# A change to a kernel

A Trainium2 kernel in Tile. Each change is traced through the code before it is run; then its result is given, and at the end why.

## The inputs

From the reference program:

~~~python
D_MODEL = 1024
BATCH = 1
SEQ = 256
DEPTH = 2
GRID_W = 64
CTX_LEN = 256
EPS = 1e-6
DEEPNORM_ALPHA = (2 * DEPTH) ** 0.25
DEEPNORM_BETA = (8 * DEPTH) ** -0.25
RET_HEADS = 8
RET_DK = 64
RET_DV = 128
RET_CHUNK = 128
RET_W = RET_HEADS * RET_DV
ATT_HEADS = 16
ATT_KV_HEADS = 4
ATT_DH = 64
ATT_W = ATT_HEADS * ATT_DH
Q_BLOCK = 128
ROPE_THETA = 10000.0
CONV_CH = 1024
CONV_K = 31
N_EXPERTS = 64
TOP_K = 8
N_GROUPS = 8
TOPK_GROUPS = 4
D_EXPERT = 256
D_SHARED = 256
ROUTED_SCALE = 2.5
MOE_BLOCK = 128
N_BRANCHES = 3
SPLIT_SIZES = (RET_HEADS * RET_DK, RET_HEADS * RET_DK, RET_W, RET_W,
               ATT_W, ATT_KV_HEADS * ATT_DH, ATT_KV_HEADS * ATT_DH,
               2 * CONV_CH, N_BRANCHES * D_MODEL)
D_IN = sum(SPLIT_SIZES)
kernel_name = 'hybrid_dit_retention_gqa_conformer_moe'
~~~

The reference program's inputs, by name, type and shape:

~~~text
x: float32 [1, 256, 1024]
c: float32 [1, 1024]
ctx: float32 [1, 256, 1024]
c_ctx: float32 [1024]
w_ada: float32 [2, 1024, 6144]
b_ada: float32 [2, 6144]
w_in: float32 [2, 1024, 9728]
ret_decay_logit: float32 [2, 2, 8]
att_q_norm: float32 [2, 64]
att_k_norm: float32 [2, 64]
conv_dw: float32 [2, 31, 1024]
conv_db: float32 [2, 1024]
conv_ln_g: float32 [2, 1024]
conv_ln_b: float32 [2, 1024]
w_ret_o: float32 [2, 1024, 1024]
w_att_o: float32 [2, 1024, 1024]
w_conv_o: float32 [2, 1024, 1024]
w_out: float32 [2, 1024, 1024]
ln1_g: float32 [2, 1024]
ln1_b: float32 [2, 1024]
w_router: float32 [2, 1024, 64]
router_bias: float32 [2, 64]
w_exp_gate: float32 [2, 64, 1024, 256]
w_exp_up: float32 [2, 64, 1024, 256]
w_exp_down: float32 [2, 64, 256, 1024]
w_sh_gate: float32 [2, 1024, 256]
w_sh_up: float32 [2, 1024, 256]
w_sh_down: float32 [2, 256, 1024]
ln2_g: float32 [2, 1024]
ln2_b: float32 [2, 1024]
~~~

## The kernel

This version passes the check below. Parts that the changes do not touch are left out, as marked.

~~~python
import numpy as np
from contextlib import ExitStack, contextmanager
import concourse.bass as bass
import concourse.tile as tile
from concourse import mybir
from concourse.bass import ds
from concourse.hw_specs import get_activation_tables
F32 = mybir.dt.float32
FR = mybir.dt.float32r
BF = mybir.dt.bfloat16
I32 = mybir.dt.int32
AF = mybir.ActivationFunctionType
OP = mybir.AluOpType
AX = mybir.AxisListType
PSUM = bass.MemoryType.PSUM
DRAM = bass.MemoryType.DRAM
D = 1024
T = 256
L = 2
EPS = 1e-6
ALPHA = (2 * L) ** 0.25
NE = 64
BIG = 3.0e38
CONV_BACK, QUERY_BACK = 300, 350
SHARE = {"ret": (1, 1), "att": (2, 2)}
LN_EXP = list(get_activation_tables("")).index("natural_log_exp_and_others")
CAPS = {0: [240, 204, 168, 164, 160, 152, 148, 144, 140, 128, 124, 120, 120, 116, 112, 112, 108, 104, 100, 100, 92, 92, 88,
# ... lines 28 to 32 left out
def spread(caps):
    kind = [(c > 64) + (c > 128) for c in caps]
    return sorted(range(NE), key=lambda s: ((kind[:s].count(kind[s]) + 0.5) / kind.count(kind[s]), s))
def blocks(cap):
    return [cap] if cap <= 128 else [128, cap - 128]
_C = {}
# ... lines 39 to 44 left out
NCONST = _off
S_RQ, S_RK, S_RV, S_RG, S_AQ, S_AK, S_AV, S_CU, S_GT = 0, 2, 4, 8, 12, 16, 17, 18, 26
def body(ctx, tc, A, out, dbg=None):
    nc = tc.nc
    pe, act, dve, pool, sp = nc.tensor, nc.scalar, nc.vector, nc.gpsimd, nc.sync
    def mkpool(name, bufs, space=None):
        kw = {} if space is None else {"space": space}
        return ctx.enter_context(tc.tile_pool(name=name, bufs=bufs, **kw))
# ... lines 53 to 56 left out
    def dump(name, ap):
        if dbg is not None and name in dbg:
            sp.dma_start(dbg[name], ap)
    nchunk = [0]
    def hilo(hi, lo, src, eng=dve):
        act.activation(hi, src, AF.Copy)
        eng.tensor_tensor(lo, src, hi, op=OP.subtract)
# ... lines 64 to 66 left out
    def split_on_pool(every):
        share.append(share[0])
        share[0] = every
        yield
        share[0] = share.pop()
    @contextmanager
    def weight_pool(name, raw, parts, own=False):
        with tc.tile_pool(name=name, bufs=1, reuse_waits="tile") as p:
            WP.append(dict(pool=p, raw=raw, parts=parts, own=own))
            yield
            WP.pop()
    def buffer(kind):
        scopes = [w for w in WP if w["own"]] if kind == "raw" else []
        scopes = scopes or WP
        i = turns[kind] % sum(w[kind] for w in scopes)
        turns[kind] += 1
        for w in scopes:
            if i < w[kind]:
                return w["pool"], w[kind]
            i -= w[kind]
    def load(ap):
        p, n = buffer("raw")
        w = p.tile([128, 2048], F32, name="raw", tag="raw", bufs=n)
        sp.dma_start(w, ap)
        return w
    def piece(w, j, nk):
        p, n = buffer("parts")
        hi, lo = (p.tile([128, 1024], FR, name=z, tag=z, bufs=n) for z in ("whi", "wlo"))
        nchunk[0] += 1
        hilo(hi, lo, w[:, j * 1024:j * 1024 + 1024], pool if share[0] and nchunk[0] % share[0] == 0 else dve)
        return tuple(z.rearrange("p (k n) -> p k n", k=nk) for z in (hi, lo))
    def chunk(ap, nk):
        w = load(ap) if isinstance(ap, bass.AP) else ap
        return [piece(w, j, nk) for j in range(2)]
    def slab(ap):
        return chunk(ap, 4)
    def w_ada(l, j):
        return A["w_ada"][l * 24 + j]
    cv = consts.tile([128, 8, 2], F32, name="cv")
    sp.dma_start(cv, A["cond"].rearrange("p (k n) -> p k n", k=8))
    FIRST = (0, 4, 1, 5, 2, 6, 3, 7)
    ctx.enter_context(weight_pool("weights", 2, 3))
    start = ctx.enter_context(ExitStack())
    start.enter_context(weight_pool("w_start", 6, 0))
    first = [load(w_ada(0, j)) for j in FIRST[:2]]
    cst = consts.tile([128, NCONST], F32, name="cst")
    sp.dma_start(cst, A["consts"])
    bT_ada = consts.tile([128, L, 6, 8], F32, name="bT_ada")
    sp.dma_start(bT_ada.rearrange("p l m k -> p (l m k)"), A["b_ada"])
    first += [load(w_ada(0, j)) for j in FIRST[2:4]]
    rows = []
    for t in range(4):
        rows.append(wk.tile([128, D], F32, name="row", tag="row", bufs=4))
        sp.dma_start(rows[t], A["tokens"][t * 128:t * 128 + 128])
    first += [load(w_ada(0, j)) for j in FIRST[4:]]
    def C(n, p=128):
        o, w = _C[n]
        return cst[:p, o:o + w]
    ident = C("ident")
    mean_d = consts.tile([128, 128], F32, name="mean_d")
    dve.memset(mean_d, 1.0 / D)
    mean_e = consts.tile([128, 128], F32, name="mean_e")
    dve.memset(mean_e, 1.0 / 128)
    ones_b = consts.tile([128, 128], BF, name="ones_b")
    dve.memset(ones_b, 1.0)
    upper_b = consts.tile([128, 128], BF, name="upper_b")
    dve.tensor_scalar(upper_b, C("iota"), C("eid"), None, op0=OP.is_gt)
    eps = consts.tile([128, 1], F32, name="eps")
# ... lines 135 to 139 left out
    def banks(*which):
        mms.append(which)
        yield
        mms.pop()
    def bank(tag="mm", bufs=1):
        if tag == "mm":
            mm_turn[mms[-1]] = i = mm_turn.get(mms[-1], -1) + 1
            tag = f"mm{mms[-1][i % len(mms[-1])]}"
        return ps.tile([128, 512], F32, name=tag, tag=tag, bufs=bufs)
    def mm(o, a, b, start, stop):
        ops = []
        for x, y in zip(a, b):
            ops += [(x[0], y[0]), (x[0], y[1])]
            if len(x) == 2:
                ops.append((x[1], y[0]))
        for i, (l_, r_) in enumerate(ops):
            pe.matmul(o, l_, r_, start=start and i == 0, stop=stop and i == len(ops) - 1)
    def rsqrt_small(P, o, var, n):
        v, a = (P.tile(list(o.shape), F32, name=z, tag="rs_" + z, bufs=2) for z in ("v", "a"))
        dve.tensor_scalar(v, var, n, EPS, op0=OP.mult, op1=OP.add)
        dve.tensor_scalar(o.bitcast(I32), v.bitcast(I32), 1, None, op0=OP.logical_shift_right)
        dve.tensor_scalar(o.bitcast(I32), o.bitcast(I32), -1.0, 1597463007.0, op0=OP.mult, op1=OP.add)
        for _ in range(3):
            dve.tensor_tensor(a, o, o, op=OP.mult)
            dve.scalar_tensor_tensor(a, a, -0.5, v, op0=OP.mult, op1=OP.mult)
            dve.scalar_tensor_tensor(o, a, 1.5, o, op0=OP.add, op1=OP.mult)
    def ln_exp_set():
        tc.keep_in_program_order(act.add_instruction(mybir.InstLoadActFuncSet(
            name=nc.get_next_instruction_name(), engine=mybir.EngineType.Activation, act_func_set_id=LN_EXP, ins=[], outs=[])))
    def rsqrt(o, var, n):
        act.activation(o, var, AF.Ln, bias=eps[:o.shape[0]], scale=n)
        act.activation(o, o, AF.Exp, scale=-0.5)
    act.activation(cv, cv, AF.Silu)
    modrow = dr.tile([L, 6, 16, 128], F32, name="modrow")
    modT = consts.tile([128, L, 6, 8, 2], F32, name="modT")
    for m in (1, 4):
        dve.tensor_scalar(bT_ada[:, :, m], bT_ada[:, :, m], 1.0, None, op0=OP.add)
    lnT = consts.tile([128, L * 4, 8], F32, name="lnT")
    sp.dma_start(lnT, A["lnT"].rearrange("p (i k) -> p i k", k=8))
    hb = consts.tile([128, 16, 512], FR, name="hb")
    def ada(l, chunks, loaded=()):
        done, last = {}, []
        def modulation(j, r):
            m, k0 = j // 4, 2 * (j % 4)
            q = bank("aux", 2)
            for i in range(2):
                pe.transpose(q[:, 2 * i:2 * i + 2], r[:, i * 128:i * 128 + 128], ident[:2, :2])
            dve.tensor_tensor(modT[:, l, m, k0:k0 + 2], q[:, :4].rearrange("p (a b) -> p a b", a=2),
                              bT_ada[:, l, m, k0:k0 + 2, None].to_broadcast([128, 2, 2]), op=OP.add)
            done[m] = done.get(m, 0) + 1
            if m > 1 and done[m] == 4:
                q = bank("aux", 2)
                pe.transpose(q[:16, :128], modT[:, l, m].rearrange("p k w -> p (k w)"), ident)
                s = wk.tile([16, 128], F32, name="modr", tag="modr")
                act.activation(s, q[:16, :128], AF.Copy)
                act.dma_start(modrow[l, m], s)
        for i, j in enumerate(chunks):
            w = loaded[i] if i < len(loaded) else load(w_ada(l, j))
            p = bank()
            r = wk.tile([2, 256], F32, name="adarow", tag="adarow", bufs=4)
            for k in range(8):
                pe.matmul(p[:2, :256], cv[:, k], w[:, k * 256:k * 256 + 256], start=k == 0, stop=k == 7)
            act.activation(r, p[:2, :256], AF.Copy)
            for c in last:
                modulation(*c)
            last = [(j, r)]
        modulation(*last[0])
    def bcast(P, ap, name, bufs=1):
        t = P.tile([128, D], F32, name=name, tag=name, bufs=bufs)
        sp.dma_start(t, ap.to_broadcast([128, D]))
        return t
    def mod_b(P, l, m, who, bufs=1):
        t = P.tile([128, D], F32, name=f"mod{m}", tag=f"mod{m}", bufs=bufs)
        ap = modrow[l:l + 1, m].rearrange("o (k w) c -> o w k c", w=2)[:, who]
        sp.dma_start(t.rearrange("p (k c) -> p k c", c=128), ap.to_broadcast([128, 8, 128]))
        return t
    lg = consts.tile([128, L * 16], F32, name="lg")
    sp.dma_start(lg, A["decay"].to_broadcast([128, L * 16]))
    e_, s_, s2, t_ = (consts.tile([128, L * 16], F32, name=n) for n in ("e_", "s_", "s2", "t_"))
# ... lines 219 to 231 left out
    lgx = consts.tile([128, 3, L * 8], F32, name="lgx")
# ... lines 233 to 237 left out
    h2d = dr.tile([512, D], F32, name="h2d")
    yd = dr.tile([512 + 128, D], F32, name="yd")
    gd = dr.tile([2, 8, 128, 512], F32, name="gd")
    xd = dr.tile([512, D], F32, name="xd")
    x1d = dr.tile([512, D], F32, name="x1d")
    def actt(name):
        return wk.tile([128, 512], F32, name=name, tag="act", bufs=3)
    def pool_of(name, side=None):
        return tc.tile_pool(name=name, bufs=1, reuse_waits="tile", side=side)
    def after_norm(l, m, ln):
        f = wk.tile([128, 2, 8, 2], F32, name="fuse", tag="fuse", bufs=1)
        g, b = (lnT[:, ln + i, :, None].to_broadcast([128, 8, 2]) for i in range(2))
        dve.tensor_tensor(f[:, 0], modT[:, l, m + 1], g, op=OP.mult)
        dve.tensor_tensor(f[:, 1], modT[:, l, m + 1], b, op=OP.mult)
        dve.tensor_tensor(f[:, 1], f[:, 1], modT[:, l, m], op=OP.add)
        return f[:, 0], f[:, 1]
    def enter(x, w, mod, hi, lo, halves=(0, 1)):
        for c in halves:
            p = bank("tr", 2)
            h_ = actt("h_")
            for k in range(4):
                ks = slice(k * 128, k * 128 + 128)
                pe.transpose(p[:, ks], x[:, c * 512 + k * 128:c * 512 + k * 128 + 128], ident)
            for k in range(4):
                ks = slice(k * 128, k * 128 + 128)
                f, b = (z[:, 4 * c + k, w:w + 1] for z in mod)
                act.activation(h_[:, ks], p[:, ks], AF.Identity, bias=b, scale=f)
            hilo(hi[:, 4 * c:4 * c + 4], lo[:, 4 * c:4 * c + 4], h_.rearrange("p (k n) -> p k n", k=4))
    def enter_mix(x, t, mod, halves=(0, 1)):
        ts = slice(t * 128, t * 128 + 128)
        enter(x, t // 2, mod, hb[:, 0:8, ts], hb[:, 8:16, ts], halves)
    def row(name):
        return wk.tile([128, D], F32, name=name, tag="row", bufs=4)
    h4 = lambda z: z.rearrange("p a (h e) -> p a h e", e=64)
    def rope(P, o, src):
        nh = src.shape[2]
        c_ = cosT[:, :, None, :].to_broadcast([128, 2, nh, 32])
        s__ = sinT[:, :, None, :].to_broadcast([128, 2, nh, 32])
        x1, x2 = src[:, :, :, 0:32], src[:, :, :, 32:64]
        for o_, y1, y2, op in ((o[:, :, :, 0:32], c_, s__, OP.subtract), (o[:, :, :, 32:64], s__, c_, OP.add)):
            tmp = P.tile([128, 2, nh, 32], F32, name="rtmp", tag="rtmp", bufs=2)
            dve.tensor_tensor(o_, x1, y1, op=OP.mult)
            dve.tensor_tensor(tmp, x2, y2, op=OP.mult)
            dve.tensor_tensor(o_, o_, tmp, op=op)
    ready = {}
    def mix(l):
        hT = [(hb[:, k], hb[:, 8 + k]) for k in range(8)]
        NQ = 512 if l == 0 else T
        NT = NQ // 128
        NS = NQ // T
        def wi(s):
            return ready.pop((l, s), None) or slab(A["w_in"][l * 38 + s])
        def wo(i, s):
            return slab(A["w_o"][(l * 4 + i) * 4 + s])
        def projT(w, n):
            o = [bank(), bank()]
            for h in range(2):
                for c in range(2):
                    mm(o[c][:, :n], [tuple(z[:, k, c * 128:c * 128 + 128] for z in w[h]) for k in range(4)],
                       [tuple(z[:, :n] for z in hT[4 * h + k]) for k in range(4)], h == 0, h == 1)
            return o
        def proj(w, src, nt):
            o = [bank().rearrange("p (a b) -> p a b", a=2) for _ in range(nt // 2)]
            for t in range(nt):
                for h in range(2):
                    mm(o[t // 2][:, t % 2], [tuple(z[:, t * 128:t * 128 + 128] for z in src[4 * h + k]) for k in range(4)],
                       [tuple(z[:, k] for z in w[h]) for k in range(4)], h == 0, h == 1)
            return o
        merged, early = [], set()
        with pool_of(f"mix{l}") as M:
            def newT():
                return [tuple(M.tile([128, NQ], FR, name="bT", tag="bT", bufs=16) for _ in range(2)) for _ in range(8)]
            def gates(br, s, ahead=False):
                gate = projT(wi(S_GT + br * 4 + s), NQ)
                sg = []
                for i in range(2):
                    sg.append(actt("sg")[:, :NQ])
                    act.activation(sg[i], gate[i][:, :NQ], AF.Copy if ahead else AF.Sigmoid)
                    if ahead:
                        act.dma_start(gd[br, 2 * s + i, :, :NQ], sg[i])
                        early.add((br, s))
                return sg
            def merge(br, bT, between=None):
                for s in range(4):
                    if between and s == 3:
                        between()
                    if (br, s) in early:
                        sg = []
                        for i in range(2):
                            sg.append(actt("sg")[:, :NQ])
                            act.dma_start(sg[i], gd[br, 2 * s + i, :, :NQ])
                            act.activation(sg[i], sg[i], AF.Sigmoid)
                    else:
                        sg = gates(br, s)
                    w = wo(br, s)
                    b = [bank(), bank()]
                    for h in range(2):
                        for c in range(2):
                            mm(b[c][:, :NQ], [tuple(z[:, k, c * 128:c * 128 + 128] for z in w[h]) for k in range(4)],
                               [bT[4 * h + k] for k in range(4)], h == 0, h == 1)
                    for i in range(2):
                        if len(merged) < 8:
                            if i == 0:
                                mg = row("mg")
                            m = mg[:, i * NQ:i * NQ + NQ]
                            dve.tensor_tensor(m, b[i][:, :NQ], sg[i], op=OP.mult)
                            merged.append(m)
                        else:
                            m = merged[2 * s + i]
                            dve.tensor_tensor(sg[i], b[i][:, :NQ], sg[i], op=OP.mult)
                            (dve if br == 1 and s == 3 else pool).tensor_tensor(m, m, sg[i], op=OP.add)
            with pool_of(f"conv{l}") as PC:
                conv_tile, conv_norm, conv_out = conv(l, PC, NQ, NS, lambda t: projT(wi(S_CU + t), NQ), newT)
                with pool_of(f"ret{l}") as P, split_on_pool(SHARE["ret"][l]):
                    bT = newT()
                    for p in retention(l, P, NQ, NS, NT, lambda s, nt: proj(wi(s), hT, nt),
                                       lambda s: projT(wi(s), NQ), bT):
                        conv_tile(2 * p)
                        conv_tile(2 * p + 1)
                    merge(0, bT, conv_norm)
                merge(2, conv_out(newT()))
            with pool_of(f"att{l}") as P, split_on_pool(SHARE["att"][l]):
                bT = newT()
                for p in attention(l, P, NQ, NS, NT, lambda s, nt: proj(wi(s), hT, nt), bT):
                    ada(l, range(8 + 4 * p, 12 + 4 * p))
                    if l == 0:
                        ada(1, FIRST[2 * p:2 * p + 2])
                    gates(1, p, True)
                merge(1, bT)
        return merged
    def stats(x_):
        st = wk.tile([128, 2, 6], F32, name="bst", tag="bst")
        mv = wk.tile([128, 2], F32, name="mv", tag="mv")
        for i in range(2):
            dve.bn_stats(st[:, i], x_[:, i * 512:i * 512 + 512])
        dve.bn_aggr(mv, st)
        return mv
    def root(mv):
        y = wk.tile([128, 1], F32, name="ny", tag="ny")
        rsqrt(y, mv[:, 1:2], 1.0)
        return y
    def normalise(x_, mv, y):
        dve.tensor_scalar(x_, x_, mv[:, 0:1], y, op0=OP.subtract, op1=OP.mult)
    def norm(x_):
        mv = stats(x_)
        v, y, a = (wk.tile([128, 1], F32, name=z, tag=z) for z in ("nv", "ny", "na"))
        dve.tensor_scalar(v, mv[:, 1:2], EPS, None, op0=OP.add)
        dve.tensor_scalar(y.bitcast(I32), v.bitcast(I32), 1, None, op0=OP.logical_shift_right)
        dve.tensor_scalar(y.bitcast(I32), y.bitcast(I32), -1.0, 1597463007.0, op0=OP.mult, op1=OP.add)
        for three in (3.0, 12.0, 768.0):
            dve.scalar_tensor_tensor(a, y, y, v, op0=OP.mult, op1=OP.mult)
            dve.scalar_tensor_tensor(y, a, -three, y, op0=OP.add, op1=OP.mult)
        dve.tensor_scalar(y, y, -1.0 / 8192, None, op0=OP.mult)
        normalise(x_, mv, y)
    def conv(l, P, NQ, NS, proj_t, newT):
        cpk = P.tile([128, 8, 34], F32, name="cpk")
        sp.dma_start(cpk, A["conv"][l].rearrange("p (t n) -> p t n", t=8))
        v = lambda z: z.rearrange("p (s n) -> p s n", s=NS)
        ys = []
        def conv_tile(t):
            pa, pg = proj_t(t)
            sg = actt("sg")[:, :NQ]
            act.activation(sg, pg[:, :NQ], AF.Sigmoid)
            G = P.tile([128, NS, T + 30], F32, name="G", tag="G", bufs=2)
            pool.memset(G[:, :, 0:15], 0.0)
            pool.memset(G[:, :, T + 15:], 0.0)
            dve.tensor_tensor(G[:, :, 15:T + 15], v(pa[:, :NQ]), v(sg), op=OP.mult)
            y = P.tile([128, NQ], F32, name="cy", tag="cy", bufs=8)
            dve.tensor_scalar(v(y), G[:, :, 0:T], cpk[:, t, 0:1], cpk[:, t, 31:32], op0=OP.mult, op1=OP.add)
            with tc.high_priority(offset=-CONV_BACK):
                for j in range(1, 31):
                    dve.scalar_tensor_tensor(v(y), G[:, :, j:j + T], cpk[:, t, j:j + 1], v(y), op0=OP.mult, op1=OP.add)
            ys.append(y)
        def conv_norm():
            def mean_of(zs):
                p = bank("aux", 2)
                pe.matmul(p[:, :NQ], mean_d, zs, start=True, stop=True)
                return p[:, :NQ]
            total, rs = (P.tile([128, NQ], F32, name=n) for n in ("csum", "crs"))
            pool.tensor_tensor(total, ys[0], ys[1], op=OP.add)
            for y in ys[2:]:
                pool.tensor_tensor(total, total, y, op=OP.add)
            mean = mean_of(total)
            for t in range(8):
                dve.tensor_tensor(ys[t], ys[t], mean, op=OP.subtract)
                sq = rs if t == 0 else actt("sq")[:, :NQ]
                act.activation(sq, ys[t], AF.Square)
                if t:
                    dve.tensor_tensor(rs, rs, sq, op=OP.add)
            ln_exp_set()
            rsqrt(rs, mean_of(rs), 1.0)
            for t in range(8):
                dve.tensor_tensor(ys[t], ys[t], rs, op=OP.mult)
                act.activation(ys[t], ys[t], AF.Silu, bias=cpk[:, t, 33:34], scale=cpk[:, t, 32:33])
        def conv_out(bT):
            for t in range(8):
                hilo(bT[t][0], bT[t][1], ys[t])
            return bT
        return conv_tile, conv_norm, conv_out
    def retention(l, P, NQ, NS, NT, proj_r, proj_t, bT):
        delta = C("delta").rearrange("p (j i) -> p j i", j=2)
        def two(name, dt=F32):
            return P.tile([128, 2, T], dt, name=name, tag=name, bufs=2)
# ... lines 441 to 457 left out
        for half in range(2):
            qT, kT = [], []
            for s0, nt, dst in ((S_RQ, NT, qT), (S_RK, 4, kT)):
# ... lines 461 to 465 left out
                for pr in range(2):
# ... lines 467 to 469 left out
                    hi = P.tile([128, nt * 128], FR, name="rqk", tag=f"rqk{s0}", bufs=4)
                    lo = P.tile([128, nt * 128], FR, name="rqk", tag=f"rqk{s0}", bufs=4)
                    hilo(hi[:, :nt * 128], lo[:, :nt * 128], p[:, :nt * 128])
                    dst.append((hi, lo))
            for pr in range(2):
                vb = proj_r(S_RV + half * 2 + pr, 4)
                vh, vl = (wk.tile([128, 4, 256], FR, name=n, tag="row", bufs=4) for n in ("vh", "vl"))
                for i in range(2):
                    h = lambda z: z.rearrange("p a (h e) -> p a h e", h=2)
                    vs, vc = P.tile([128, 2, 2], F32, name="vs", tag="vs", bufs=2), actt("vc").rearrange("p (a b) -> p a b", a=2)
# ... lines 480 to 485 left out
                for hh in range(2):
                    rgs.append(P.tile([128, NQ], F32, name="rg", tag="rg", bufs=2))
                    act.activation(rgs[hh], gt[hh][:, :NQ], AF.Silu)
                ln_exp_set()
                for hh in range(2):
# ... lines 491 to 496 left out
                    for w in range(NS):
                        qs = slice(w * T, w * T + T)
                        pairs = [(0, ml), (1, mx)] if w == 0 else [(1, ml)]
                        for ip, (kp, mk) in enumerate(pairs):
                            s_p = bank("tr", 2)
                            for j in range(2):
                                js = slice(kp * T + j * 128, kp * T + j * 128 + 128)
                                mm(s_p[:, j * T:j * T + T], [tuple(z[o:o + 64, js] for z in kT[pr])],
                                   [tuple(z[o:o + 64, qs] for z in qT[pr])], True, True)
                            a, ah, al = actt("sa").rearrange("p (j i) -> p j i", j=2), two("sah", FR), two("sal", FR)
                            dve.scalar_tensor_tensor(a, s_p.rearrange("p (j i) -> p j i", j=2), 0.125, mk,
# ... lines 508 to 512 left out
                    y = P.tile([128, NQ], F32, name="ry", tag="ry", bufs=2)
                    sq = actt("sq")[:, :NQ]
                    act.activation(sq, yp[:, :NQ], AF.Square)
                    vp = bank("aux", 2)
                    pe.matmul(vp[:, :NQ], mean_e, sq, start=True, stop=True)
                    rs = actt("rs")[:, :NQ]
                    rsqrt(rs, vp[:, :NQ], 1.0)
# ... lines 520 to 523 left out
    def attention(l, P, NQ, NS, NT, proj_r, bT):
        nrm = P.tile([128, 2, 64], F32, name="nrm")
        sp.dma_start(nrm.rearrange("p a e -> p (a e)"), A["qk_norm"][l:l + 1].to_broadcast([128, 128]))
        dve.tensor_scalar(nrm[:, 0], nrm[:, 0], 0.125, None, op0=OP.mult)
        def heads(s, nt, which):
            bs = [h4(b) for b in proj_r(s, nt)]
            nb = len(bs)
            z = P.tile([128, 4, 256], F32, name="z", tag="z", bufs=2)
            zn = P.tile([128, 512], F32, name="P", tag="P", bufs=4).rearrange("p (a n) -> p a n", a=2)
            ss, rr = (P.tile([128, 2, 2, 4], F32, name=n, tag=n, bufs=2) for n in ("ss", "rr"))
# ... lines 534 to 544 left out
        def turned(z, pr, nt, n, tag, bufs):
            p = bank("tr", 2)
            for t in range(nt):
                pe.transpose(p[:, t * 128:t * 128 + 128], z[:, t, pr * 128:pr * 128 + 128], ident)
            hi = P.tile([128, n], FR, name=tag, tag=tag, bufs=bufs)
            lo = P.tile([128, n], FR, name=tag, tag=tag, bufs=bufs)
            hilo(hi, lo, p[:, :n])
            return hi, lo
# ... lines 553 to 555 left out
        vh = P.tile([128, 4, 256], FR, name="avh")
        vl = P.tile([128, 4, 256], FR, name="avl")
        for i in range(2):
            hilo(vh[:, 2 * i:2 * i + 2], vl[:, 2 * i:2 * i + 2], vb[i])
        def queries(s):
            z = heads(S_AQ + s, NT, 0)
            return [turned(z, pr, NT, NQ, "aqT", 8) for pr in range(2)]
        qT = {0: queries(0)}
        for s in range(4):
            g = s // 2
            for pr in range(2):
# ... lines 567 to 573 left out
                for w in range(NS):
# ... lines 575 to 578 left out
                    for hh in range(2):
                        o = 64 * hh
                        pth = P.tile([128, 4, T], FR, name="pth", tag="pth", bufs=2)
                        ptl = P.tile([128, 4, T], FR, name="ptl", tag="ptl", bufs=2)
                        for qt in range(2):
                            qs = slice(w * T + qt * 128, w * T + qt * 128 + 128)
                            s_p = bank("aux", 2)[:, :nk * 128]
                            mm(s_p, [(qh[o:o + 64, qs], ql[o:o + 64, qs])],
                               [tuple(z_[o:o + 64, k0 * 128:512] for z_ in kT[g])], True, True)
                            st = P.tile([128, 2], F32, name="st", tag="st", bufs=4)
                            dve.tensor_reduce(st[:, 0:1], s_p, axis=AX.X, op=OP.max, negate=True)
                            pr_ = P.tile([128, 512], F32, name="P", tag="P", bufs=4)[:, :nk * 128]
                            act.activation(pr_, s_p, AF.Exp, bias=st[:, 0:1], accum_out=st[:, 1:2])
# ... lines 592 to 599 left out
                        mm(ob[:, hh], [(vh[:, k0 + k, vs], vl[:, k0 + k, vs]) for k in range(nk)],
                           [(pth[:, k], ptl[:, k]) for k in range(nk)], True, True)
                    for hh in range(2):
                        o = 64 * hh
                        qs = slice(w * T, w * T + T)
                        hilo(dst[0][o:o + 64, qs], dst[1][o:o + 64, qs], ob[o:o + 64, hh])
    def moe(l, merged, x_src):
        NT = 4 if l == 0 else 2
        NQ = NT * 128
        NS = NT // 2
        caps = CAPS[l]
        seq = spread(caps)
        with pool_of(f"moe{l}") as K, ExitStack() as es:
            def keep(name, shape, dt=F32):
                return K.tile(shape, dt, name=name)
# ... lines 615 to 619 left out
            rowp = [[K.tile([128, D], FR, name=f"row{z}{t}") for z in range(2)] for t in range(NT)] if gather else []
            routing = es.enter_context(ExitStack())
            Y = routing.enter_context(pool_of(f"rows{l}"))
            routing.enter_context(weight_pool(f"w_out{l}", 0, 5 - l))
            R = routing.enter_context(pool_of(f"route{l}"))
            def rt(name, shape, dt=F32):
                return R.tile(shape, dt, name=name)
# ... lines 627 to 640 left out
            def choose(t):
# ... lines 642 to 645 left out
                lg2 = R.tile([128, 64], F32, name="lg2", tag="lg2", bufs=2)
# ... lines 647 to 650 left out
                top, gs, gt, gm, et, gsum = (R.tile([128, n], F32, name=z, tag=z, bufs=2) for z, n in (
# ... lines 652 to 676 left out
            def weights(src, j):
                return chunk(src[:, j * 2048:j * 2048 + 2048], 2)
            def halves_gu(w, h, o, xh):
                for i in range(2):
                    mm(o, [xh(4 * h + 2 * i + k) for k in range(2)], [tuple(z[:, k] for z in w[i]) for k in range(2)],
                       h == 0 and i == 0, h == 1 and i == 1)
            def swiglu(o, b, n):
                sg = K.tile([128, 256], F32, name="sgl", tag="sgl", bufs=2)
                act.activation(sg[:n], b[:n, 0:256], AF.Silu)
                dve.tensor_tensor(o[:n], b[:n, 256:512], sg[:n], op=OP.mult)
            def hidden_T(hid, n):
                p = bank("tr", 2)
                for f in range(2):
                    pe.transpose(p[:, f * n:f * n + n], hid[:n, f * 128:f * 128 + 128], ident[:n, :n])
                return p[:, :2 * n].rearrange("p (f n) -> p f n", f=2)
            def hid_tiles():
                return [K.tile([128, 2, 128], FR, name="hid2", tag="hid2", bufs=4) for _ in range(2)]
            def dense(src, hx, use):
                w, sh = [weights(src, j) for j in range(2)], {}
                def up(t):
                    o = bank()
                    for h in range(2):
                        halves_gu(w[h], h, o, lambda k: hx(t, k))
                    hid = K.tile([128, 256], F32, name="hid", tag="hid", bufs=2)
                    swiglu(hid, o, 128)
                    sh[t] = hid_tiles()
                    hilo(*sh[t], hidden_T(hid, 128))
                def down(t):
                    if len(w) < 3:
                        w.append(weights(src, 2))
                    for c in range(2):
                        o = bank()
                        mm(o, [tuple(z[:, f] for z in sh[t]) for f in range(2)],
                           [tuple(z[:, f] for z in w[2][c]) for f in range(2)], True, True)
                        use(t, c, o)
                return up, down
            gb, bb = bcast(Y, A["ln"][l, 0:1], "lng"), bcast(Y, A["ln"][l, 1:2], "lnb")
            rowm = {}
            def by_rows(t):
                if t % 2 == 0:
                    rowm.update({m: mod_b(Y, l, m, t // 2) for m in (4, 3)})
                dve.tensor_tensor(xr[t], xr[t], gb, op=OP.mult)
                pool.tensor_tensor(xr[t], xr[t], bb, op=OP.add)
                act.dma_start(x1d[t * 128:t * 128 + 128], xr[t])
                h_ = Y.tile([128, D], F32, name="h2")
                dve.tensor_tensor(h_, xr[t], rowm[4], op=OP.mult)
                pool.tensor_tensor(h_, h_, rowm[3], op=OP.add)
                act.dma_start(h2d[t * 128:t * 128 + 128], h_)
                if gather:
                    hilo(*rowp[t], h_)
            ysh = {}
            def put(t, c, o):
                if c == 0:
                    ysh[t] = row("ysh")
                act.activation(ysh[t][:, c * 512:c * 512 + 512], o, AF.Copy)
                if c == 1:
                    act.dma_start(yd[t * 128:t * 128 + 128], ysh[t])
            def shared(*tiles):
                if not steps:
                    with split_on_pool(1):
                        steps.extend(dense(A["w_shared"][l], lambda t, k: tuple(z[:, k] for z in h2T[t]), put))
                for t in tiles:
                    steps[0](t)
                    with split_on_pool(1):
                        steps[1](t)
# ... lines 742 to 781 left out
            ep = bank("aux", 2)
            pe.matmul(ep[0:1, 0:64], C("eid", 64), perm, start=True, stop=True)
            dve.tensor_copy(eid, ep[0:1, 0:64])
            pp = bank("aux", 2)
# ... lines 786 to 795 left out
            for src, dst in ((gateT, gts), (posT, pos)):
                q = bank("aux", 2)
                for t in range(NT):
                    pe.matmul(q[:, t * 64:t * 64 + 64], src[:, t * 128:t * 128 + 128], perm, start=True, stop=True)
                act.activation(dst, tiles(q), AF.Copy)
            pool.tensor_copy(vals[:, :, :, 0], C("tok")[:, :NT, None].to_broadcast([128, NT, 64]))
# ... lines 802 to 806 left out
            op_ = bank("aux", 2)
            pe.matmul(op_[:, 0:1], mean_e, ov, start=True, stop=True)
            dve.tensor_scalar(ovi, op_[:, 0:1], 128.0, None, op0=OP.mult)
            dve.tensor_tensor(over, over, gts, op=OP.mult)
            def blk(s):
                return blocks(caps[seq[s]])
            GN = 8
# ... lines 814 to 830 left out
            def one_hot(s, to=None):
                ohs[s] = []
                for b, n in enumerate(blk(s)):
                    if to is None:
                        oh = K.tile([128, NT, 128], F32, name="oh", tag="oh", bufs=2)[:, :, :n]
                    else:
                        n = times(n) * 64
                        oh = to[:, :, first_slot[s, b]:first_slot[s, b] + n]
                    dve.scalar_tensor_tensor(oh, C("iota")[:, None, :n].to_broadcast([128, NT, n]), b * 128.0,
                                             pos[:, :, seq[s]:seq[s] + 1].to_broadcast([128, NT, n]),
                                             op0=OP.add, op1=OP.is_equal)
                    ohs[s].append(oh if to is None else oh.bitcast(F32))
            def new_tables():
                pend.append(bank("aux", 2))
                dve.memset(pend[0][:, :3 * (GN + 1)], 0.0)
            def table(s, flush=False):
# ... lines 847 to 856 left out
                tab = K.tile([128, GN + 1, 3], F32, name="tab", tag="tab", bufs=6)
                act.activation(tab[:, :m], pend[0][:, :3 * m].rearrange("p (s c) -> p s c", c=3), AF.Copy)
                ix = K.tile([128, GN + 1, 2], I32, name="ix", tag="ix", bufs=6)
                fx = K.tile([128, GN + 1], F32, name="fx", tag="fx", bufs=2)
# ... lines 861 to 867 left out
            def one_hots(j):
                if j < len(batches):
                    ohb[j] = K.tile([128, NT, 256], FR, name="ohb", tag="ohb", bufs=2)
                    new_tables()
                    for s in batches[j]:
                        one_hot(s, ohb[j])
            def tables(j):
                if j < len(batches):
                    for s in batches[j]:
                        table(s, s == batches[j][-1])
# ... lines 878 to 892 left out
            n_raw = 6 if gather else 7
            es.enter_context(weight_pool(f"w_moe{l}", n_raw, 0, True))
            if gather:
                WP[0]["own"] = True
                n_raw += WP[0]["raw"]
            turns["raw"] = 0
# ... lines 899 to 906 left out
            def ahead(n_raw, n_parts):
                while len(raws) < min(n_raw, len(order)):
                    s, j = order[len(raws)]
                    if s not in regs:
                        regs[s] = sp.value_load(eid[0:1, seq[s]:seq[s] + 1], min_val=0, max_val=63)
                    src = A["w_exp"][ds(regs[s] + l * 64, 1)].rearrange("o p n -> p (o n)")
                    raws.append(load(src[:, j * 2048:j * 2048 + 2048]))
                while len(parts) < min(n_parts, 256):
                    q = len(parts)
                    c = index[q // 4, q % 4 // 2]
                    ahead(c + 1, 0)
                    parts.append(piece(raws[c], q % 2, 2))
            LP, LR = 3, 6
# ... lines 920 to 923 left out
            if not gather:
                for i in range(2):
                    w = WP[0]["pool"].tile([128, 2048], F32, name="raw", tag="raw", bufs=WP[0]["raw"])
                    xgs += [w[:, :D], w[:, D:]]
                E = es.enter_context(pool_of(f"slots{l}"))
                for i in range(2):
                    xgs.append(E.tile([128, D], F32, name=f"xg{i}"))
            turn, nslot = [0], [0]
            def fetch(ix, rows_):
                xg = xgs[turn[0] % len(xgs)]
                turn[0] += 1
                pool.indirect_dma_start(out=xg[:rows_], out_offset=None, in_=h2d[:],
                                        in_offset=bass.IndirectOffsetOnAxis(ap=ix[:rows_, 0:1], axis=0))
                return xg
            def slot():
                nslot[0] += 1
                return hb[:, nslot[0] % 16].rearrange("p (k n) -> p k n", k=4)
# ... lines 941 to 974 left out
            def picked(j, s):
                def block(b, n):
                    f = 2 * first_slot[s, b]
                    if n <= 64:
                        return lambda k: (hb[:, 8 * (j % 2) + k, f:f + 128],)
                    return lambda k: tuple(hb[:, 8 * (j % 2) + k, f + z:f + z + n] for z in (0, 128))
                return [block(b, n) for b, n in enumerate(blk(s))]
            def take(s, i):
                q = 4 * s + i
                ahead(index[s, i // 2] + LR, q + LP + 1)
                return parts[q]
            def start(s):
                if s >= 64:
                    return
                xhs[s] = [fetch(tabs[s][b][1], n) for b, n in enumerate(blk(s))]
            def finish_in(s):
                if s < 64:
                    xhs[s] = [turned(xg, n) for xg, n in zip(xhs[s], blk(s))]
            def gate_up(s, i):
                if s >= 64:
                    return
                if i == 0:
                    os_[s] = [bank() for _ in blk(s)]
                w = take(s, i)
                for b, n in enumerate(blk(s)):
                    xh = xhs[s][b]
                    mm(os_[s][b][:128 if n <= 64 else n], [xh(2 * i + k) for k in range(2)],
                       [tuple(z[:, k] for z in w) for k in range(2)], i == 0, i == 3)
            def activate(s):
# ... lines 1004 to 1006 left out
                for b, n in enumerate(blk(s)):
                    o = os_[s][b]
                    hid = E.tile([128, 256], F32, name="hidp", tag="hidp", bufs=3)
# ... lines 1010 to 1017 left out
            def turn_hidden(s):
                if s < 0:
                    return
                shs[s] = []
                for hid, n in zip(hids[s], blk(s)):
                    n = max(n, 64)
                    hT_ = E.tile([128, 2, 128], F32, name="hT_", tag="hT_", bufs=4)
                    act.activation(hT_[:, :, :n], hidden_T(hid, n), AF.Copy)
                    shs[s].append(hT_)
# ... lines 1027 to 1043 left out
            def general():
# ... lines 1045 to 1059 left out
                with tc.For_i(0, 64, 1) as s:
                    e = sp.value_load(eid[0:1, ds(s, 1)], min_val=0, max_val=63)
                    gcol = K.tile([128, 4], F32, name="gcol", tag="gcol", bufs=2)
                    dve.tensor_copy(gcol[:, :NT], over[:, :, ds(s, 1)].rearrange("p t o -> p (t o)"))
                    def add(t, c, o):
                        cs = slice(c * 512, c * 512 + 512)
                        dve.scalar_tensor_tensor(acc[t][:, cs], o, gcol[:, t:t + 1], acc[t][:, cs],
                                                 op0=OP.mult, op1=OP.add)
# ... lines 1068 to 1082 left out
            with tc.If(flag > 0):
                with weight_pool(f"x_moe{l}", 1, 0, True):
                    general()
            turns["raw"] = 0
            E = es.enter_context(pool_of(f"hidden{l}"))
# ... lines 1088 to 1116 left out
                    gate_up(s, 2)
                    gate_up(s, 3)
                    activate(s)
                    if not gather and n + 1 < 64:
                        one_hot(n + 1)
                    if gather and s < 64 and i == 0:
                        one_hots(j + 2)
                    down(s - 1)
            es.close()
            WP[0]["own"] = False
            with pool_of(f"post{l}") as P:
                fs = [P.tile([128, D], F32, name=f"f{t}") for t in range(NT)]
                gb, bb = (P.tile([128, D], F32, name=n) for n in ("lng", "lnb"))
                xs = [P.tile([128, D], F32, name=f"x{t}") for t in range(NT)]
                if l + 1 < L:
                    mod = after_norm(l + 1, 0, 4 * l + 2)
                def add(t, eng):
                    eng.tensor_tensor(fs[t], fs[t], g5[t // 2], op=OP.mult)
                    dve.scalar_tensor_tensor(xs[t], xs[t], ALPHA, fs[t], op0=OP.mult, op1=OP.add)
                def leave(t, eng):
                    dve.tensor_tensor(xs[t], xs[t], gb, op=OP.mult)
                    eng.tensor_tensor(xs[t], xs[t], bb, op=OP.add)
                    act.dma_start((xd if l + 1 < L else out)[t * 128:t * 128 + 128], xs[t])
                with tc.manual_schedule():
                    if l + 1 < L:
                        w = load(A["w_in"][(l + 1) * 38 + S_RQ])
                    for t in range(NT):
                        sp.dma_start(xs[t], x1d[t * 128:t * 128 + 128])
                    g5 = [mod_b(P, l, 5, w_, NS) for w_ in range(NS)]
                    for t in range(NT):
                        sp.dma_start(fs[t], yd[t * 128:t * 128 + 128])
                    for i, z in ((2, gb), (3, bb)):
                        sp.dma_start(z, A["ln"][l, i:i + 1].to_broadcast([128, D]))
                    ln_exp_set()
                    if l + 1 < L:
                        ready[l + 1, S_RQ] = [piece(w, j, 4) for j in range(2)]
                    add(0, dve)
                    mv = [stats(xs[0])]
                    ys_ = [root(mv[0])]
                    add(1, pool)
                    if l + 1 < L:
                        normalise(xs[0], mv[0], ys_[0])
                        mv.append(stats(xs[1]))
                        enter_mix(xs[0], 0, mod, (0,))
                        ys_.append(root(mv[1]))
                        enter_mix(xs[0], 0, mod, (1,))
                        normalise(xs[1], mv[1], ys_[1])
                        enter_mix(xs[1], 1, mod)
                    else:
                        mv.append(stats(xs[1]))
                        ys_.append(root(mv[1]))
                        normalise(xs[0], mv[0], ys_[0])
                        leave(0, pool)
                        normalise(xs[1], mv[1], ys_[1])
                        leave(1, dve)
                for t in range(2, NT):
                    add(t, pool if t % 2 else dve)
                    m_ = stats(xs[t])
                    normalise(xs[t], m_, root(m_))
                    enter_mix(xs[t], t, mod)
                if l + 1 < L:
                    with tc.high_priority(offset=-100):
                        for t in range(NT):
                            leave(t, pool)
    xT = start.enter_context(pool_of("tokens")).tile([128, 8, 512], F32, name="xT")
    for t in range(4):
        for c in range(2):
            p = bank("tr", 2)
            for k in range(4):
                pe.transpose(p[:, k * 128:k * 128 + 128], rows[t][:, (4 * c + k) * 128:(4 * c + k) * 128 + 128], ident)
            dve.tensor_copy(xT[:, 4 * c:4 * c + 4, t * 128:t * 128 + 128], p.rearrange("p (k n) -> p k n", k=4))
    ada(0, FIRST, first)
    for k in range(8):
        h_ = actt("h_")
        for w in range(2):
            ws = slice(w * T, w * T + T)
            f, b = (modT[:, 0, m, k, w:w + 1] for m in (1, 0))
            act.activation(hb[:, k, ws], xT[:, k, ws], AF.Identity, bias=b, scale=f)
            dve.tensor_scalar(h_[:, ws], xT[:, k, ws], f, b, op0=OP.mult, op1=OP.add)
        dve.tensor_tensor(hb[:, 8 + k], h_, hb[:, k], op=OP.subtract)
    with pool_of("start") as P:
        z = P.tile([128, D], F32, name="z0")
        pool.memset(z, 0.0)
        act.dma_start(yd[512:640], z)
    start.close()
    for l in range(L):
        with weight_pool(f"w_mix{l}", l, l):
            merged = mix(l)
        moe(l, merged, A["tokens"] if l == 0 else xd)
def constants():
    c = np.zeros((128, NCONST), np.float32)
    def put(n, v):
        o, w = _C[n]
        c[:, o:o + w] = v
    p = np.arange(128)
    put("ident", np.eye(128))
    put("iota", np.arange(128)[None])
    put("tok", np.arange(4)[None] * 128 + p[:, None])
    put("eid", p[:, None])
    put("caps0", np.array(CAPS[0])[None])
    put("caps1", np.array(CAPS[1])[None])
    f32 = np.float32
    inv = (f32(10000.0) ** (-np.arange(16, dtype=f32) / f32(16))).astype(f32)
    t = np.arange(T)
    r_, c_ = (t // 64).astype(f32), (t % 64).astype(f32)
    ang = np.concatenate([r_[:, None] * inv, c_[:, None] * inv], 1).astype(f32)
    put("cos", np.cos(ang).reshape(2, 128, 32).transpose(1, 0, 2).reshape(128, 64))
    put("sin", np.sin(ang).reshape(2, 128, 32).transpose(1, 0, 2).reshape(128, 64))
    j = (np.arange(2)[None, :, None] * 128 + p[:, None, None])
    i = np.arange(256)[None, None, :]
    put("delta", (i - j).reshape(128, 512))
    put("dummy", 512 + p[:, None])
    return c
def pack(i):
    g = {k: np.asarray(v) for k, v in i.items()}
    def slabs(w):
        l, d, n = w.shape
        return w.reshape(l, 8, 128, n // 256, 256).transpose(0, 3, 2, 1, 4).reshape(l * (n // 256), 128, 2048)
    a = {}
    a["consts"] = constants()
    a["tokens"] = np.concatenate([g["x"][0], g["ctx"][0]], 0)
    cc = np.stack([g["c"][0], g["c_ctx"]], -1)
    a["cond"] = cc.reshape(8, 128, 2).transpose(1, 0, 2).reshape(128, 16)
    a["w_ada"] = slabs(g["w_ada"])
    a["b_ada"] = g["b_ada"].reshape(L * 48, 128).T
    w = g["w_in"]
    cu = w[:, :, 4608:6656].reshape(L, D, 2, 8, 128).transpose(0, 1, 3, 2, 4).reshape(L, D, 2048)
    aq = w[:, :, 3072:4096].reshape(L, D, 2, 2, 4, 64).transpose(0, 1, 2, 4, 3, 5).reshape(L, D, 1024)
    ao = g["w_att_o"].reshape(L, 2, 2, 4, 64, D).transpose(0, 1, 3, 2, 4, 5).reshape(L, D, D)
    a["w_in"] = slabs(np.concatenate([w[:, :, :3072], aq, w[:, :, 4096:4608], cu, w[:, :, 6656:]], 2))
    wo = np.stack([g["w_ret_o"], ao, g["w_conv_o"], g["w_out"]], 1)
    a["w_o"] = slabs(wo.reshape(L * 4, D, D))
    a["decay"] = g["ret_decay_logit"].reshape(1, L * 16)
    a["qk_norm"] = np.concatenate([g["att_q_norm"], g["att_k_norm"]], 1)
    cp = np.concatenate([g["conv_dw"], g["conv_db"][:, None], g["conv_ln_g"][:, None], g["conv_ln_b"][:, None]], 1)
    a["conv"] = cp.transpose(0, 2, 1).reshape(L, 8, 128, 34).transpose(0, 2, 1, 3).reshape(L, 128, 272)
    a["ln"] = np.stack([g["ln1_g"], g["ln1_b"], g["ln2_g"], g["ln2_b"]], 1)
    a["lnT"] = a["ln"].reshape(L * 4, 8, 128).transpose(2, 0, 1).reshape(128, L * 32)
    a["w_router"] = g["w_router"].reshape(L, 8, 128, 64).transpose(0, 2, 1, 3).reshape(L, 128, 512)
    a["router_bias"] = g["router_bias"]
    def ffn(wg, wu, wd):
        n = wg.shape[0]
        gu = np.concatenate([wg, wu], -1).reshape(n, 8, 128, 512).transpose(0, 2, 1, 3).reshape(n, 128, 4096)
        return np.concatenate([gu, wd.reshape(n, 2, 128, 2, 512).transpose(0, 2, 3, 1, 4).reshape(n, 128, 2048)], 2)
    a["w_exp"] = ffn(*(g[k].reshape((L * NE,) + g[k].shape[2:]) for k in ("w_exp_gate", "w_exp_up", "w_exp_down")))
    a["w_shared"] = ffn(g["w_sh_gate"], g["w_sh_up"], g["w_sh_down"])
    return {k: np.ascontiguousarray(v) for k, v in a.items()}
def kernel(**inputs):
    import concourse.bacc as bacc
    from concourse.bass_utils import run_bass_kernel_spmd
    a = pack(inputs)
    nc = bacc.Bacc("TRN2", target_bir_lowering=False, num_devices=1)
    A = {k: nc.dram_tensor(f"in_{k}", v.shape, mybir.dt.from_np(v.dtype), kind="ExternalInput").ap() for k, v in a.items()}
    out = nc.dram_tensor("out_0", (T, D), F32, kind="ExternalOutput").ap()
    with tile.TileContext(nc) as tc, ExitStack() as ctx:
        body(ctx, tc, A, out)
    r = run_bass_kernel_spmd(nc, [{f"in_{k}": v for k, v in a.items()}], core_ids=[0])
    return np.asarray(r.results[0]["out_0"]).reshape(1, T, D)
~~~

## The check

Each version is built for the chip and then run in the instruction-level simulator with its race detector on. The run must end, and the outputs must be finite and agree with the reference within bounds. A version can fail by a data race, a semaphore race, a deadlock, NaN or inf, wrong values, a read of memory that it has not written, or a refusal by the build. The simulator fills memory that was never written with NaN and refuses most reads of bytes that still belong to an earlier tile. Tile gives a tile its slot at its first write; tiles of one tag take their slots in the order in which the code first writes them, while other ready work may be reordered; a deadlock over slots is found when the kernel is built.

## Change 1, to the kernel above

~~~diff
--- before.py
+++ after.py
@@ -359,10 +359,8 @@
             with pool_of(f"att{l}") as P, split_on_pool(SHARE["att"][l]):
                 bT = newT()
                 for p in attention(l, P, NQ, NS, NT, lambda s, nt: proj(wi(s), hT, nt), bT):
-                    ada(l, range(8 + 4 * p, 12 + 4 * p))
-                    if l == 0:
-                        ada(1, FIRST[2 * p:2 * p + 2])
-                    gates(1, p, True)
+                    if l: ada(l, range(8 + 4 * p, 12 + 4 * p))
+                    if l: gates(1, p, True)
                 merge(1, bT)
         return merged
     def stats(x_):
@@ -1186,6 +1184,8 @@
                 pe.transpose(p[:, k * 128:k * 128 + 128], rows[t][:, (4 * c + k) * 128:(4 * c + k) * 128 + 128], ident)
             dve.tensor_copy(xT[:, 4 * c:4 * c + 4, t * 128:t * 128 + 128], p.rearrange("p (k n) -> p k n", k=4))
     ada(0, FIRST, first)
+    ada(0, range(8, 24))
+    ada(1, FIRST)
     for k in range(8):
         h_ = actt("h_")
         for w in range(2):
~~~

### Trace

1. The diff.
- Hunk 1, the attention loop of `mix`: `ada(l, range(8 + 4 * p, 12 + 4 * p))` and `gates(1, p, True)` now run only for l = 1; `ada(1, FIRST[2 * p:2 * p + 2])` is removed. Touches `modT`, `modrow`, `gd`, `early`, tags "raw", "whi"/"wlo", "act", "adarow", "modr", PSUM "mm" and "aux", and the path `merge(1, bT)` takes in layer 0.
- Hunk 2, after `ada(0, FIRST, first)`: adds `ada(0, range(8, 24))` and `ada(1, FIRST)`, 24 loads of [128, 2048] fp32. Touches "raw" in "weights" and "w_start", `modT`, `modrow`.

2. Coverage of `modT`. `FIRST` holds j = 0..7, so m = j // 4 = 0, 1. `range(8, 24)` gives m = 2..5: j = 8 writes m 2, k0 0; j = 13 writes m 3, k0 2; j = 23 writes m 5, k0 6. `ada(1, FIRST)` writes layer 1, m 0 and 1. Layer 1 m 2..5 still come from the loop: p = 0 gives 8..11, p = 3 gives 20..23. The yield in `attention` is left out; the old slice `FIRST[2 * p:2 * p + 2]` and `merge`'s `range(4)` fit p = 0..3. Every slice written before is still written, once.

3. Does `done` still fire in one long call? `done[m] == 4` with `m > 1`: `modulation` runs one chunk late, so chunk 11 is handled on trip j = 12 and stores `modrow[0, 2]`; `modulation(*last[0])` handles 23 and stores `modrow[0, 5]`. Four stores, as before. `ada(1, FIRST)` has m ≤ 1 and stores none, as before.

4. Inputs of the moved calls. `act.activation(cv, cv, AF.Silu)` and the `+ 1.0` on `bT_ada[:, :, m]` for both layers precede the first `ada`. `w_ada(1, 7)` is index 31 of 48. Readers (`mod_b`, `after_norm(l + 1, 0, ...)`) come later. The startup loop reads `modT[:, 0, 1]` and `modT[:, 0, 0]`, which the new calls do not write; a coarse dependency would only delay it. `wk`, `ps` and `dr` are pool tiles, tracked by Tile.

5. Raw slots at the start. WP = "weights" (raw 2) and "w_start" (raw 6), sum 8. `first` uses turns 0..7: two in "weights", six in "w_start". New loads: turn 8, i = 0, "weights", waits for the tile of j = 0, released after its eight matmuls in `ada(0, FIRST, first)`. Turn 10 goes to "w_start". Turn 31, i = 7, "w_start", reuses the tile of turn 23. Can a load wait on a reader that waits on it? Each tile is read only by its own chunk's matmuls, earlier in the code, and those need `cv` and a bank freed by `act.activation(r, p[:2, :256], AF.Copy)`. No cycle. `start.close()` comes after both calls, so "w_start" is open. No new tag or `bufs`, so space is unchanged.

6. "adarow" has `bufs=4` with two live (current and `last`). "aux" has 2: the `modT` add frees the first `q` before the `modrow` transpose result is copied. "modr" is freed by `act.dma_start(modrow[l, m], s)`. All chains run backwards in code order.

7. `turns["raw"]` shifts. After `start.close()` it is 32 rather than 8; in `mix(0)` the sum is 2 + 0, so i = 0 either way, and both values pick "weights". In `moe` it is reset by `turns["raw"] = 0`. Fewer loads in attention only shift the rotation.

8. Layer 0 `merge(1, bT)`: `early` lacks (1, s), so `sg = gates(br, s)` with Sigmoid applied straight from PSUM. Does `hT` still hold the layer input? `hb` is rewritten only in `moe`; `bT` is in pool M. The slab index `S_GT + 4 + s` = 30..33 is what the early call read. Sigmoid of an fp32 copy equals Sigmoid of the bank. `gd[1]` is neither written nor read in layer 0; `early` is new per `mix`, and layer 1 writes `gd[1, 2 * s + i, :, :256]` before reading it.

9. Slots on that path. Parts sum is 3 in `mix(0)`. s = 0: gate pieces take two slots; `projT` consumes them into two banks; `wo` piece 0 takes the third, piece 1 waits for gate piece 0, whose matmuls need only `hb` and banks. "act" has 3 slots: two `sg` live; at s = 1 the second `sg` waits for s = 0's first, released by `tensor_tensor(m, m, sg[i], op=OP.add)`, which depends on s = 0 work alone. Banks: `b[c]` may reuse a gate bank, freed by the Sigmoid that needs only an "act" slot. The default `mms` list and "act" uses inside `attention` are left out; those are earlier in code than `merge`. `split_on_pool` 2 shifts which engine forms `lo`; its operands are SBUF, legal for GpSimd. The removed `gd` round trip takes only its own waits.

10. ScalarE neighbours. The new Copy activations sit among Identity ones; the Trainium skill, "ScalarE: Activation LUTs", states that copy and identity are in every table set. Sigmoid in `merge(1)` stood there before.

11. Weighing. No fault was found: coverage is complete, reads follow writes, and slot waits point backwards. The riskiest new access is the inline `gates(1, s)` in layer 0 with three part slots and three "act" slots, closed by `projT` finishing the gate pieces before `w = wo(br, s)`. The version is expected to pass.

Verdict before the run: it passes the check (chance of passing: 88 in 100).

### Result

The version passed the check.

## Why change 1 passed

A near version read memory that it had not written, or went out of bounds:

~~~text
RuntimeError: Attempt to read data for sbuf tensor modT_114 (id: 26) accessed memory that's uninitialized
~~~

From that version to this one:

~~~diff
--- before.py
+++ after.py
@@ -1185,4 +1185,6 @@
             dve.tensor_copy(xT[:, 4 * c:4 * c + 4, t * 128:t * 128 + 128], p.rearrange("p (k n) -> p k n", k=4))
     ada(0, FIRST, first)
+    ada(0, range(8, 24))
+    ada(1, FIRST)
     for k in range(8):
         h_ = actt("h_")
~~~

Hunk 1 of change 1 removes every `ada` call from layer 0's attention loop. Those calls wrote `modT[:, 0, 2..5]` (chunks 8..23) and, through `ada(1, FIRST[2 * p:2 * p + 2])`, `modT[:, 1, 0]` and `modT[:, 1, 1]`. The version holds because `ada(0, range(8, 24))` and `ada(1, FIRST)` write the same slices at the start, before any reader.

The rule comes from the check and the message: for most reads, bytes of a tile must be written before they are read. The near version lacks exactly these two lines, so in it those slices of `modT` have no writer, and the simulator reports `modT_114` read "uninitialized". The message does not name the reader. Among the printed lines, `after_norm(l + 1, 0, 4 * l + 2)` reads `modT[:, 1, 1]` and `modT[:, 1, 0]`. An earlier reader of layer 0's m = 3, 4 is likely in the left-out part of `moe`, since `after_norm` forms `modT[:, l, m + 1]` and `modT[:, l, m]`.

The second risk was `merge(1, bT)` calling `gates(br, s)` inline in layer 0, with three part slots and three "act" slots. It holds because the matmuls of `projT` that free the gate pieces stand before `w = wo(br, s)` in the code and need nothing from it, and each `sg` slot is freed by work that stands earlier in the code. Behaviour on a chip: not run.

The trace in hindsight. Step 2 decided it: j = 8..23 gives m = 2..5 of layer 0 and `ada(1, FIRST)` gives m = 0, 1 of layer 1, the slices that have no writer in the near version, whose message names `modT` but no slice.

Step 2 rested on the left-out yield of `attention` (p = 0..3), step 8 on no left-out line of `retention` or `attention` rewriting `hb`, step 9 on the left-out default `mms` list. The pass settles the slot questions of steps 5, 6 and 9 for the build, and the values of step 8 for the simulator. The trace ranked the inline `gates` as the riskiest access; the near run points to `modT` coverage.

To carry over. When calls that fill slices of a shared tile such as `modT` are moved out of a loop or put under a condition, list the slices the old trips wrote for each layer and match each one to a new writer that stands before its first reader.
